# A change to a kernel

A Trainium2 kernel in Tile. Each change is traced through the code before it is run; then its result is given, and at the end why.

## The inputs

From the reference program:

~~~python
D_MODEL = 1024
BATCH = 1
SEQ = 1024
DEPTH = 1
CHUNK = 64
HEAD_DIM = 64
M_HEADS = 4
R_HEADS = 6
W_HEADS = 6
M_WIDTH = M_HEADS * HEAD_DIM
R_WIDTH = R_HEADS * HEAD_DIM
W_WIDTH = W_HEADS * HEAD_DIM
MIX_WIDTH = M_WIDTH + R_WIDTH + W_WIDTH
CONV_WIDTH = 4
W_LORA = 64
A_LORA = 64
G_LORA = 128
D_FF = -(-8 * D_MODEL // (3 * 256)) * 256
M_COLS = 4 * M_WIDTH + 2 * M_HEADS
R_COLS = 4 * R_WIDTH
W_COLS = 3 * W_WIDTH + W_LORA + A_LORA + G_LORA
P_COLS = M_COLS + R_COLS + W_COLS
RMS_EPS = 1e-6
HEAD_LN_EPS = 1e-5
RWKV_LN_EPS = 64e-5
ROPE_BASE = 10000.0
M_INIT = -1e30
kernel_name = "hybrid_mlstm_retention_rwkv7_trunk"
_first_inputs = setup_inputs
_narrow_inputs = setup_inputs
~~~

The reference program's inputs, by name, type and shape:

~~~text
x: float32 [1, 1024, 1024]
w_in: float32 [1, 1024, 3976]
ln1_g: float32 [1, 1024]
ln2_g: float32 [1, 1024]
lnf_g: float32 [1024]
m_conv: float32 [1, 4, 512]
m_b_i: float32 [1, 4]
m_b_f: float32 [1, 4]
m_ln_g: float32 [1, 256]
rw_mu: float32 [1, 1408]
rw_w0: float32 [1, 384]
rw_w_up: float32 [1, 64, 384]
rw_a0: float32 [1, 384]
rw_a_up: float32 [1, 64, 384]
rw_g_up: float32 [1, 128, 384]
rw_k_k: float32 [1, 384]
rw_k_a: float32 [1, 384]
rw_r_k: float32 [1, 384]
rw_ln_g: float32 [1, 384]
rw_ln_b: float32 [1, 384]
w_out: float32 [1, 1024, 1024]
w_gate: float32 [1, 1024, 2816]
w_up: float32 [1, 1024, 2816]
w_down: float32 [1, 2816, 1024]
~~~

## The kernel

This version passes the check below. Parts that the changes do not touch are left out, as marked.

~~~python
import math
from contextlib import ExitStack, nullcontext
from itertools import chain
import numpy as np
import concourse.bass as bass
import concourse.tile as tile
from concourse import mybir
from concourse._compat import with_exitstack
F32 = mybir.dt.float32
F32R = mybir.dt.float32r
AF = mybir.ActivationFunctionType
ALU = mybir.AluOpType
# ... lines 13 to 15 left out
P = 128
T = 1024
D = 1024
HF = 512
KT = 8
DH = 64
NC64 = 16
D_FF = 2816
FT = D_FF // P
# ... lines 25 to 45 left out
@with_exitstack
def trunk_kernel(ctx: ExitStack, tc: tile.TileContext, a: dict, out: bass.AP):
    nc = tc.nc
    V, S, G, PE, SY = nc.vector, nc.scalar, nc.gpsimd, nc.tensor, nc.sync
    const = ctx.enter_context(tc.tile_pool(name="const", bufs=1))
    act = ctx.enter_context(tc.tile_pool(name="act", bufs=4))
    dram = ctx.enter_context(tc.tile_pool(name="dram", bufs=1, space=DRAM))
    WRAW, WHL = 3, 4
    wp = ctx.enter_context(tc.tile_pool(name="wp", bufs=1))
    ev = ctx.enter_context(tc.tile_pool(name="ev", bufs=4))
    ps_a = ctx.enter_context(tc.tile_pool(name="ps_a", bufs=3, space=PSUM))
    ps_m = ctx.enter_context(tc.tile_pool(name="ps_m", bufs=3, space=PSUM))
    ps_c = ctx.enter_context(tc.tile_pool(name="ps_c", bufs=2, space=PSUM))
    def acc_tile():
        return ps_a.tile([P, HF], F32, name="acc", tag="acc")
    def misc_tile():
        return ps_m.tile([P, HF], F32, name="misc", tag="misc")
    def chain_tile():
        return ps_c.tile([P, HF], F32, name="chain", tag="chain")
    vec = const.tile([P, NVEC], F32, name="vec")
    SY.dma_start(out=vec, in_=a["vec"])
    def vc(name, i=0):
        lo = VEC[name][0] + i
        return vec[:, lo:lo + 1]
    def cc(name):
        lo, hi = CST[name]
        return cst[:, lo:hi]
    def split_hi(hi, src, scale=1.0):
# ... lines 74 to 84 stand in the diff
        split_hi(hi, raw)
        split_lo(lo, raw, hi, eng)
        return [(hi[:, j, :], lo[:, j, :]) for j in range(hi.shape[1])]
    def split_parts(parts, eng=None):
        return [w for p in parts for w in w_split(p, eng)]
    def load_w(src, eng=None):
        return split_parts([w_part(src[:, k:k + 4]) for k in (0, 4)], eng)
    def three(ps, w, xh, xl, ks=range(KT)):
        for k in ks:
            hi, lo = w[k]
            PE.matmul(ps, lhsT=hi, rhs=xh[:, k, :], start=(k == 0), stop=False)
            PE.matmul(ps, lhsT=hi, rhs=xl[:, k, :], start=False, stop=False)
            dense[0] = PE.matmul(ps, lhsT=lo, rhs=xh[:, k, :], start=False, stop=(k == KT - 1)).ins
    clock, events = [10.0], {}
# ... lines 99 to 104 stand in the diff
        live = [[0.0, None, g] for g in gens + sharing]
        holder = None
        while live:
            ready = [math.inf if (holder and s is not holder and s[2] in sharing) else
                     max(s[0], events.get(s[1], math.inf)) if s[1] else s[0] for s in live]
            clock[0] = max(clock[0], min(ready))
            s = next(s for s, r in zip(live, ready) if r <= clock[0])
            with nullcontext() if s[2] in sharing or dense[0] is None else tc.issue_after(dense[0]):
                got = next(s[2], None)
            if s is holder:
                holder = None
            if got is None:
                live.remove(s)
            elif isinstance(got, str):
                s[0], s[1] = clock[0], got
            else:
                clock[0] += got[0]
                s[0], s[1] = clock[0] + got[1], None
                if len(got) == 3:
                    holder = s
    QUARTERS = (range(0, 2), range(2, 4), range(4, 6), range(6, 8))
    PART, TOK = 6 * 0.23, 12 * 0.47e-3
    def rms_stats(pool, acc, ntt, tag, dst):
        ps = misc_tile()
        for t in range(ntt):
            for j, s in enumerate(acc):
                PE.matmul(ps[:, t:t + 1], lhsT=s[:, t * P:(t + 1) * P], rhs=ones1, start=(j == 0), stop=(j == len(acc) - 1))
        ms = pool.tile([P, KT], F32, name="ms", tag=f"ms{tag}")
# ... lines 133 to 138 left out
    two = (0, 1)
    ym_dram = [dram.tile([HF, 256], F32, name=f"ym_dram{h}", tag=f"ym_dram{h}") for h in two]
    yw_dram = [dram.tile([2, P, HF], F32, name=f"yw_dram{h}", tag=f"yw_dram{h}") for h in two]
    gate_dram = [dram.tile([6, P, HF], F32, name=f"gate_dram{h}", tag=f"gate_dram{h}") for h in two]
    add_dram = [dram.tile([3, P, HF], F32, name=f"add_dram{h}", tag=f"add_dram{h}") for h in two]
    mqk_dram = [dram.tile([4, P, HF], F32, name=f"mqk_dram{h}", tag=f"mqk_dram{h}") for h in two]
    v_dram = [dram.tile([HF, 2048], F32, name=f"v_dram{h}", tag=f"v_dram{h}") for h in two]
# ... lines 146 to 150 left out
    def rows_of(q):
        return slice(q * 64, (q + 1) * 64)
    big = ctx.enter_context(tc.tile_pool(name="big", bufs=2))
    ph1 = ctx.enter_context(ExitStack())
    sb = ph1.enter_context(tc.tile_pool(name="sb", bufs=1, reuse_waits="tile"))
    at = ph1.enter_context(tc.tile_pool(name="at", bufs=1, reuse_waits="tile"))
    NT = 9
    LAT, CHAIN, INV, ATT, NORM, MIX = (1.2, 1.6), 3.4, 28.0, 4.0, 4.0, 1.6
    def tmp(shape=None, name="t"):
        t = sb.tile([P, 520], F32, name=name, tag="t", bufs=NT)
        if shape is None:
            return t[:, 0:HF]
        n = int(np.prod(shape[1:]))
        v = t[:shape[0], 0:n]
        if len(shape) == 3:
            v = v.rearrange("p (a b) -> p a b", b=shape[2])
        return v
    def etmp(n=HF, name="e"):
        return ev.tile([P, 516], F32, name=name, tag="ev")[:, 0:n]
    xh, xl = zip(*([act.tile([P, KT, HF], F32R, name="act", tag="act") for _ in two] for _ in two))
    raw = [big.tile([P, KT, HF], F32, name="x_raw", tag="E") for _ in two]
    cst = const.tile([P, NCST], F32, name="cst")
    def load_x(h, k, n=2):
        SY.dma_start(out=raw[h][:, k:k + n], in_=a["xT"][:, k:k + n, h * HF:(h + 1) * HF])
# ... lines 175 to 183 left out
    SY.dma_start(out=cst, in_=a["cst"])
    first += [w_cm(2), [sb.tile([P, KT, P], F32, name="first_w", tag="kb")]]
    SY.dma_start(out=first[2][0], in_=a["w_cm"][5])
# ... lines 187 to 192 left out
    S.activation(ones1, neghalf[:, 0:1], AF.Copy, scale=-2.0)
# ... lines 194 to 199 left out
    hw0 = const.tile([P, 3], F32, name="hw0")
    V.tensor_scalar(hw0, vec[:, VEC["w0"][0]:VEC["w0"][1]], 0.5, None, ALU.mult)
    ha0 = const.tile([P, 3], F32, name="ha0")
    V.tensor_scalar(ha0, vec[:, VEC["a0"][0]:VEC["a0"][1]], 0.5, None, ALU.mult)
    up = sb.tile([P, 384], F32, name="up", tag="up")
    SY.dma_start(out=up, in_=a["wa_up"])
    sums = [[tmp(name="sqa") for _ in two] for _ in two]
    def split_x(h, k):
        xt, hi = raw[h][:, k, :], xh[h][:, k, :]
        S.activation(hi, xt, AF.Copy, scale=vc("ln1_g", k))
        V.scalar_tensor_tensor(xl[h][:, k, :], in0=xt, scalar=vc("ln1_g", k), in1=hi.bitcast(F32),
                               op0=ALU.mult, op1=ALU.subtract)
    def square_x(h, k):
        xt, acc = raw[h][:, k, :], sums[h][k % 2]
        sq = tmp(name="sq") if k > 1 else acc
# ... lines 215 to 229 left out
    def scale_x():
        h = len(scaled)
        scaled.append(h)
        rms_stats(sb, sums[h], 4, "a", rstd[:, 4 * h:4 * h + 4])
        ps = misc_tile()
        rms_expand(ps, rstd, 4 * h, 4)
        S.copy(out=RS[:, h * HF:(h + 1) * HF], in_=ps)
# ... lines 237 to 248 left out
    w_hi, w_lo = (sb.tile([P, KT, P], F32R, name="first_hl", tag="X", bufs=2) for _ in two)
# ... lines 250 to 252 left out
    def proj(*tiles, ws=None, between=iter(())):
        ws = ws or [load_w(a["w_cm"][idx], V) for idx, _ in tiles]
        for h in range(2):
            for (idx, done), w in zip(tiles, ws):
# ... lines 257 to 263 left out
                yield (PART, 0.0, True) if h == 0 or w is not ws[-1] else (PART, 0.0)
# ... lines 265 to 268 left out
    carries = sb.tile([P, 11], F32, name="carry", tag="carry")
    def shift_mix(idx, alloc_p, alloc_m, done):
        carry = carries[:, idx:idx + 1]
        def mix(h, ps):
# ... lines 273 to 281 left out
            S.activation(m, p[:, 1:HF + 1], AF.Copy, scale=omu[:, idx:idx + 1])
# ... lines 283 to 286 left out
    def take_wa(h, m):
        S.activation(m[0:64, :], m[0:64, :], AF.Tanh)
        wa.append(m)
    rkv = {}
    def rwkv_proj():
        rp = lambda: tmp((P, HF + 1), "rp")
        tiles = [shift_mix(0, rp, lambda: sb.tile([P, HF], F32, name="wa", tag="wa", bufs=2), take_wa)]
        for i in range(3):
            if i:
                yield f"taken{i - 1}"
            for n, j in (("r", 2), ("k", 5), ("v", 8)):
                def take(h, m, n=n, i=i):
                    rkv[n, i, h] = m
                    if n == "v":
                        signal(f"rkv{i}{h}", 1.5)
                tiles.append(shift_mix(j + i, rp, tmp, take))
            if i == 0:
                yield from proj(*tiles[:3], ws=first, between=x_steps())
                tiles = tiles[3:]
            for tile_ in tiles:
                yield from proj(tile_)
            tiles = []
    c3 = lambda z: z.rearrange("p (c t) -> p c t", t=64)
    hv, hv_E = {}, {}
    def rwkv_prep():
        for i in range(3):
            for h in range(2):
                yield f"rkv{i}{h}"
                if i:
                    yield f"chain{i - 1}{h}"
                yield from rwkv_half(i, h, *(rkv[n, i, h] for n in "rkv"))
    def rwkv_half(i, h, r, k, v):
        ch = slice(i * P, (i + 1) * P)
        pa = misc_tile()
        PE.matmul(pa, lhsT=up[64:128, ch], rhs=wa[h][64:128, :], start=True, stop=True)
        pw = misc_tile()
# ... lines 323 to 328 stand in the diff
        S.activation(t1, kk, AF.Square)
        pn = misc_tile()
        for t in range(4):
            PE.matmul(pn[:, 2 * t:2 * t + 2], lhsT=t1[:, t * P:(t + 1) * P], rhs=cc("ind"), start=True, stop=True)
        rn = sb.tile([P, 8], F32, name="rn", tag="rn")
        V.tensor_scalar(rn, pn[:, 0:8], 1e-24, None, ALU.max)
        G.tensor_tensor(rn, rn, neghalf[:, 0:8], ALU.pow)
        yield 2.6, 4.0
        S.activation(t1, th, AF.Identity, scale=hka[:, i:i + 1], bias=oka[:, i:i + 1])
        V.tensor_tensor(k, k, t1, ALU.mult)
        V.scalar_tensor_tensor(t1, in0=r, scalar=vc("r_k", i), in1=k, op0=ALU.mult, op1=ALU.mult)
        pb = misc_tile()
        PE.matmul(pb, lhsT=cc("bones"), rhs=t1, start=True, stop=True)
        V.tensor_tensor(t1, pb, v, ALU.mult)
        S.activation(t1, t1, AF.Identity, bias=vc("ln_b", i))
        SY.dma_start(out=add_dram[h][i], in_=t1)
        X = sb.tile([P, 8, 2, 64], F32, name="X", tag="X", bufs=2)
        pt = misc_tile()
        for t in range(4):
            PE.matmul(pt[:, t * P:(t + 1) * P], lhsT=v[:, t * P:(t + 1) * P], rhs=cc("center"), start=True, stop=True)
        p4 = pt.rearrange("p (t q d) -> p t q d", t=4, q=2)
        S.copy(out=X[64:128, 1::2, 0, :], in_=p4[64:128, :, 0, :])
# ... lines 351 to 358 stand in the diff
        er = tmp((P, 8, 65), "er")
        G.memset(er[:, :, 0:1], 1.0)
        S.activation(er[:, :, 1:65], c3(cs), AF.Exp, scale=-EDEC)
        ek = cs
        S.activation(ek, cs, AF.Exp, scale=EDEC)
        if h:
            signal(f"taken{i}", 3.0)
        yield 2.0, 6.0
        pe = misc_tile()
        for t in range(4):
            for q in range(2):
                PE.matmul(pe[rows_of(q), t * P:(t + 1) * P],
                          lhsT=rn[:, 2 * t + q:2 * t + q + 1].broadcast_to([P, 64]), rhs=ident,
                          start=True, stop=True)
        V.tensor_tensor(kk, kk, pe, ALU.mult)
        V.tensor_scalar(th, th, -0.5, -0.5, ALU.mult, ALU.add)
        V.tensor_tensor(th, th, kk, ALU.mult)
        E = big.tile([P, 8, 2, 256], F32, name="E", tag="E")
        kb = sb.tile([P, 8, 2, 64], F32, name="kb", tag="kb")
        for q in range(2):
            rows = rows_of(q)
            V.tensor_tensor(kb[rows, :, q, :], c3(th)[rows], c3(ek)[rows], ALU.mult)
            V.tensor_tensor(kb[rows, :, 1 - q, :], c3(k)[rows], c3(ek)[rows], ALU.mult)
            V.tensor_tensor(E[rows, :, q, 128:192], c3(kk)[rows], er[rows, :, 0:64], ALU.mult)
            G.tensor_tensor(E[rows, :, q, 192:256], c3(r)[rows], er[rows, :, 1:65], ALU.mult)
# ... lines 384 to 394 stand in the diff
                msk = cc("mask_k").unsqueeze(1).broadcast_to([P, 4, 64])
                V.tensor_tensor(E[orow, cs4, q, 192:256], g4[rows, :, 0:64], msk[rows], ALU.mult)
                V.tensor_tensor(E[orow, cs4, q, 128:192], g4[orow, :, 0:64], msk[orow], ALU.mult)
                V.tensor_tensor(E[:, cs4, q, 64:128], g4[:, :, 64:128],
                                cc("mask_r").unsqueeze(1).broadcast_to([P, 4, 64]), ALU.mult)
        dl = sb.tile([P, 8], F32, name="dl", tag="dl", bufs=3)
        G.tensor_copy(dl, er[:, :, 64])
        inv = rwkv_inverse_issue(i, h, E)
        hv_E[i, h] = E, inv
        signal(f"ab{i}{h}", 3.0)
        yield 2.2, 4.0
        V.tensor_tensor(kb, kb, er[:, :, 64:65].unsqueeze(3).broadcast_to([P, 8, 2, 64]), ALU.mult)
        for c0 in range(0, 8, 4):
            pt = misc_tile()
            for c in range(4):
                PE.transpose(out=pt[:, c * P:(c + 1) * P], in_=kb[:, c0 + c, :, :].rearrange("p a t -> p (a t)"),
                             identity=ident)
            S.copy(out=E[:, c0:c0 + 4, :, 0:64], in_=pt.rearrange("p (c q d) -> p c q d", c=4, q=2))
        hv[i, h] = dict(E=E, X=X, dl=dl)
        signal(f"prep{i}{h}", 1.0)
        yield 1.0, 1.0
    blk = lambda q, b: slice((1 - q) * 64 + b * 32, (1 - q) * 64 + b * 32 + 32)
    col = lambda b: slice(192 + b * 32, 224 + b * 32)
    lane = lambda g: slice(32 * g, 32 * g + 32)
    def rwkv_inverse_issue(i, h, E):
        ab_d = dram.tile([2, 2, 8, 32, 32], F32, name="ab_d", tag=f"ab_d{i}{h}")
        for q in range(2):
            for b in range(2):
                SY.dma_start(out=ab_d[b, q].rearrange("c s t -> s c t"), in_=E[blk(q, b), :, q, col(b)])
        return ab_d
    def rwkv_inverse():
        for i in range(3):
            for h in range(2):
                yield f"ab{i}{h}"
                E, ab_d = hv_E[i, h]
                MN = sb.tile([P, 32, 32], F32, name="MN", tag="MN")
                R = sb.tile([P, 8, 32], F32, name="R", tag="R")
                SY.dma_start(out=MN, in_=ab_d.rearrange("b q c s t -> (b q c) (s t)").unsqueeze(0).broadcast_to([4, 32, 1024]))
                SY.dma_start(out=R, in_=ab_d.rearrange("b q c (j g) t -> g (b q c) j t", g=4))
                yield 0.0, 11.0
                mf = MN.rearrange("p s t -> p (s t)")
                tv = ev.tile([P, 516], F32, name="rt", tag="ev")[:, 0:480].rearrange("p (s t) -> p s t", t=32)
                with late(V):
                    V.tensor_tensor(tv, mf[:, 34:34 + 15 * 66:66].unsqueeze(2).broadcast_to([P, 15, 32]), MN[:, 2:31:2], ALU.mult)
                V.tensor_tensor(MN[:, 1:30:2], MN[:, 1:30:2], tv, ALU.add)
                for u in range(1, 31, 2):
                    n, w = (u + 4) // 4, 31 - u
                    tv = sb.tile([P, 256], F32, name="rt", tag="tq", bufs=2)[:, 0:2 * n * w].rearrange("p (s j t) -> p s j t", j=2, t=w)
                    V.tensor_tensor(tv, R[:, 0:n, u:u + 2].unsqueeze(3).broadcast_to([P, n, 2, w]),
                                    MN[:, u:u + 2, u + 1:32].unsqueeze(1).broadcast_to([P, n, 2, w]), ALU.mult)
                    for j in range(2):
                        V.tensor_tensor(R[:, 0:n, u + 1:32], R[:, 0:n, u + 1:32], tv[:, :, j], ALU.add)
                yield 0.0, INV
                r_d = dram.tile([2, 2, 8, 32, 32], F32, name="r_d", tag=f"r_d{i}{h}")
                rf = R.rearrange("p s t -> p (s t)")
                for g in range(4):
                    G.memset(rf[lane(g), g::36], 1.0)
                SY.dma_start(out=r_d.rearrange("b q c (j g) t -> g (b q c) j t", g=4), in_=R)
                T11, Q = (sb.tile([P, 8, 32], F32, name="tq", tag="tq", bufs=2) for _ in two)
                for q in range(2):
                    for b in range(2):
                        SY.dma_start(out=E[blk(q, b), :, q, col(b)], in_=r_d[b, q].rearrange("c s t -> s c t"))
                yield 0.0, 9.0
# ... lines 458 to 463 stand in the diff
                    for q in range(2):
                        PE.matmul(q3[blk(q, 1), c, :], lhsT=E[blk(q, 0), c, q, col(1)], rhs=T11[blk(q, 0), c, :],
                                  start=True, stop=True)
                for q in range(2):
                    S.copy(out=Q[blk(q, 1)], in_=q3[blk(q, 1)])
                for c in range(8):
                    for q in range(2):
                        PE.matmul(r3[blk(q, 0), c, :], lhsT=Q[blk(q, 1), c, :], rhs=E[blk(q, 1), c, q, col(1)],
                                  start=True, stop=True)
                for q in range(2):
                    S.copy(out=E[blk(q, 0), :, q, col(1)], in_=r3[blk(q, 0)])
                signal(f"inv{i}{h}", 2.5)
                yield 1.7, 3.0
    def rwkv_chain():
        for i in range(3):
            yield from rwkv_chain_pair(i)
    def rwkv_chain_pair(i):
        st = None
        for h in range(2):
            yield f"inv{i}{h}"
            yield f"prep{i}{h}"
            E, X, dl = (hv[i, h][n] for n in ("E", "X", "dl"))
            for c in range(8):
                if c == 7 and h == 0:
                    yield f"prep{i}1"
                if c % 4 == 0:
                    if len(yws) > 1:
                        yield f"out{len(yws) - 2}"
                    yw = sb.tile([P, 4, 64], F32, name="yw", tag="yw", bufs=2)
                    var = sb.tile([P, 4], F32, name="yvar", tag="yvar", bufs=2)
                first, last = h == 0 and c == 0, h == 1 and c == 7
                if first:
                    st = sb.tile([P, 64], F32, name="st", tag="st", bufs=2)
                    G.memset(st, 0.0)
                    for q in range(2):
                        G.memset(X[rows_of(q), 0, q, :], 0.0)
                chn = chain_tile()
                pm = sb.tile([P, 64], F32, name="pm", tag="pm", bufs=2)
                for q in range(2):
                    PE.matmul(chn[rows_of(1 - q), 0:64], lhsT=E[:, c, q, 128:192], rhs=X[:, c, q, :],
# ... lines 504 to 506 left out
                for q in range(2):
                    PE.matmul(chn[rows_of(q), 64:128], lhsT=E[rows_of(1 - q), c, q, 192:256], rhs=pm[rows_of(1 - q), :],
                              start=False, stop=True, skip_group_check=True)
                for q in range(2):
                    d, o = rows_of(q), rows_of(1 - q)
                    PE.matmul(chn[o, 192:256], lhsT=E[d, c, q, 192:256], rhs=st[d, :], start=False, stop=False,
# ... lines 513 to 516 left out
                for q in range(2):
                    if not last:
                        PE.matmul(chn[rows_of(q), 128:192], lhsT=E[:, c, q, 0:64], rhs=X[:, c, q, :], start=False, stop=True,
                                  skip_group_check=True)
                for q in range(2):
                    PE.matmul(chn[rows_of(1 - q), 192:256], lhsT=E[:, c, q, 64:128], rhs=X[:, c, q, :], start=False, stop=True,
                              skip_group_check=True)
                if not last:
                    nX, n = (X, c + 1) if c < 7 else (hv[i, 1]["X"], 0)
                    nst = sb.tile([P, 64], F32, name="st", tag="st", bufs=2)
                    for q in range(2):
                        d = rows_of(q)
# ... lines 529 to 532 left out
                S.activation(sb.tile([P, 64], F32, name="ysq", tag="ysq"), chn[:, 192:256], AF.Square,
                             accum_out=var[:, c % 4:c % 4 + 1])
                if not last:
# ... lines 536 to 543 left out
    def rwkv_out():
        yield "gate"
        for i in range(3):
            for h in range(2):
                yield f"prep{i}{h}"
                for b in range(2):
                    n = 4 * i + 2 * h + b
                    sl = slice(b * 256, b * 256 + 256)
                    gate = lambda: sb.tile([P, 256], F32, name="gate", tag="gate", bufs=2)
# ... lines 553 to 562 left out
                    for c in range(4):
                        for q in range(2):
                            o = rows_of(1 - q)
                            PE.matmul(pt[rows_of(q), c * 64:(c + 1) * 64], lhsT=yw[o, c, :], rhs=ident[o, o], start=True, stop=True)
# ... lines 567 to 578 left out
    def rwkv_gate():
        gup = a_tile("gup")
        SY.dma_start(out=gup, in_=a["g_up"])
        def take(h, s):
            S.activation(s, s, AF.Tanh, scale=0.5)
            V.tensor_scalar(s, s, 0.5, 0.5, ALU.mult, ALU.add)
            for i in range(3):
                pg = misc_tile()
                PE.matmul(pg, lhsT=gup[:, i * P:(i + 1) * P], rhs=s, start=True, stop=True)
                for w in range(2):
                    g = etmp(name="g")
                    S.activation(g, pg, AF.Copy, scale=1.0 if w else vc("ln_g", i))
                    SY.dma_start(out=gate_dram[h][3 * w + i], in_=g)
        yield from proj(shift_mix(1, lambda: etmp(HF + 1, "gp"), lambda: etmp(name="sgl"), take))
        signal("gate", 5.0)
        yield 5.0, 0.0
    def mlstm_proj(j):
        carry = sb.tile([P, 3], F32, name="carry3", tag="carry3", bufs=2)
        def conv(h, ps):
# ... lines 598 to 606 left out
            S.activation(cv, p[:, 3:HF + 3], AF.Copy, scale=vc("conv", 4 * j + 3))
# ... lines 608 to 611 left out
            S.activation(th, cv, AF.Tanh, scale=0.5)
# ... lines 613 to 616 left out
    def tok_proj(g, ts=range(KT)):
        n = 264 if g == 0 else 256
        vh = {0: (0, 4), 5: (0, 4), 6: (0, 2)}.get(g)
        gc = {1: slice(0, 256), 6: slice(128, 256), 7: slice(0, 256)}.get(g)
        nv = vh[1] if vh else 0
        w = []
        for part in [w_part(a[f"w_tm{g}"][:, k:k + 2]) for k in range(0, KT, 2)]:
            if nv:
                heads = part[:, :, 0:64 * nv].rearrange("p k (h d) -> p k h d", d=64)
                mean = sb.tile([P, 2, nv], F32, name="wmean", tag="wmean", bufs=2)
# ... lines 627 to 630 left out
        for t in ts:
# ... lines 632 to 635 left out
                rot = at.tile([P, P], F32, name="rot", tag="rot", bufs=2)
                SY.dma_start(out=rot, in_=a["rot"][:, t, :])
            for k in range(KT):
                PE.matmul(o, lhsT=xh[h][:, k, sl], rhs=w[k][0], start=(k == 0), stop=False)
                PE.matmul(o, lhsT=xh[h][:, k, sl], rhs=w[k][1], start=False, stop=False)
                dense[0] = PE.matmul(o, lhsT=xl[h][:, k, sl], rhs=w[k][0], start=False, stop=(k == KT - 1)).ins
# ... lines 642 to 644 left out
            if g == 0:
                S.activation(vt, o[:, 0:256], AF.Copy, scale=rstd[:, t:t + 1])
                S.activation(GT[:, :, t, :], o[:, 256:264].rearrange("p (w h) -> p w h", h=4), AF.Copy, scale=rstd[:, t:t + 1])
            elif g in (2, 3, 4):
                v4, o4 = (z.rearrange("p (h x d) -> p h x d", x=2, d=32) for z in (vt, o))
                cs = rot.rearrange("p (w x d) -> p w x d", w=2, x=2)
# ... lines 651 to 654 left out
                for x in range(2):
                    V.scalar_tensor_tensor(b4[:, :, x, :], in0=o4[:, :, 1 - x, :], scalar=rstd[:, t:t + 1],
                                           in1=cs[:, 1, x:x + 1, :].broadcast_to([P, 4, 32]), op0=ALU.mult, op1=ALU.mult)
                G.tensor_tensor(v4, v4, b4, ALU.add)
            elif vh:
# ... lines 660 to 663 left out
            if gc:
                S.activation(vt[:, gc], o[:, gc], AF.Tanh, scale=rhalf[:, t:t + 1])
# ... lines 666 to 674 left out
        return at.tile([P, 384], F32, name=name, tag="a", bufs=11)[0:parts, 0:n]
    def mlstm_gates():
        lanes = [a_tile("gl", parts=32).rearrange("p (n t) -> p n t", n=3) for _ in two]
# ... lines 678 to 686 left out
        S.activation(t0, t0, AF.Ln, bias=1.0)
# ... lines 688 to 692 left out
        SY.dma_start(out=bl_d[0].unsqueeze(1), in_=t1[:, P - 1:P])
        SY.dma_start(out=bl_d[1].unsqueeze(1), in_=gf[:, P - 1:P])
# ... lines 695 to 702 left out
        SY.dma_start(out=mp_d.rearrange("(c h) -> h c", h=4), in_=mp[:, 0:8])
        mpl = at.tile([32, 1], F32, name="mpl", tag="mpl")
        SY.dma_start(out=mpl, in_=mp_d.unsqueeze(1))
# ... lines 706 to 710 left out
        SY.dma_start(out=g_d, in_=t1)
        V.tensor_tensor(gf, gf, t1, ALU.add)
        S.activation(gf, gf, AF.Exp, scale=-1.0)
        S.activation(gi, t1, AF.Exp, scale=-1.0, bias=mpl)
        S.activation(t0, gg, AF.Exp, bias=ng)
        V.tensor_scalar(t0, t0, 0.125, None, ALU.mult)
        dec = at.tile([32, 1], F32, name="dec", tag="dec")
        S.activation(dec, mpl, AF.Exp, bias=ng)
        d_d = dram.tile([32], F32, name="d_d", tag="d_d")
        SY.dma_start(out=d_d.unsqueeze(1), in_=dec)
        decr = at.tile([P, 8, 2], F32, name="decr", tag="decr")
        dfull = at.tile([P, 32], F32, name="dfull", tag="dfull")
        SY.dma_start(out=dfull, in_=d_d.unsqueeze(0).broadcast_to([P, 32]))
        dv = dfull.rearrange("r (c p q) -> r q c p", q=2, p=2)
        for q in range(2):
            S.copy(out=decr[rows_of(q)], in_=dv[rows_of(q), q])
        tok = at.tile([P, 4, 8, 4], F32, name="gtok", tag="gtok")
        pt = misc_tile()
        for w, z in enumerate((gg, gf, gi, t0)):
            PE.transpose(out=pt[:, w * 32:(w + 1) * 32], in_=z, identity=ident[0:32, 0:32])
        S.copy(out=tok, in_=pt[:, 0:P].rearrange("p (w c h) -> p w c h", w=4, c=8))
        mg.update(g_d=g_d, decr=decr, gs=tok[:, 0], emr=tok[:, 1], iw=tok[:, 2], sw=tok[:, 3])
    CS, RR = {}, {}
    def head_norm(y, n, eps, sq, gate):
        S.activation(sq, y, AF.Square)
        var = sb.tile([P, 8], F32, name="var", tag="var", bufs=2)[:, 0:n]
# ... lines 737 to 743 left out
    def chunk_of(c):
        return c // 4, slice((c % 4) * P, (c % 4) * P + P)
    def mlstm_load(c):
        h2, sl = chunk_of(c)
        qT, kT = (a_tile("mq", 256).rearrange("p (k t) -> p k t", k=2) for _ in two)
# ... lines 749 to 752 left out
        SY.dma_start(out=MV[:, :, 0:64], in_=v_dram[h2][sl, 0:256].rearrange("p (h d) -> p h d", d=64))
# ... lines 754 to 759 left out
    def mlstm_weights(c, ws):
        for q, w in enumerate(ws):
            G.tensor_tensor(w, w, cc("causal").unsqueeze(1).broadcast_to([P, 2, P]), ALU.add)
    def mlstm_exps(c, ws):
        for q, w in enumerate(ws):
            for p in range(2):
                hd = 2 * p + q
                S.activation(w[:, p, :], w[:, p, :], AF.Exp, scale=-1.0, bias=mg["gs"][:, c, hd:hd + 1])
    def mlstm_chunk(c, qT, kT, MV, ws):
        h2, sl = chunk_of(c)
        og = a_tile("og", 256)
        SY.dma_start(out=og, in_=v_dram[h2][sl, 256:512])
        hh = a_tile("hh", 260).rearrange("p (h d) -> p h d", h=4)
        scores = [misc_tile() for _ in two]
        for p in range(2):
            for q, pss in enumerate(scores):
                rows = rows_of(q)
                PE.matmul(pss[:, p * P:(p + 1) * P], lhsT=kT[rows, p, :], rhs=qT[rows, p, :], start=True, stop=True)
        for q, pss in enumerate(scores):
            rows = rows_of(q)
# ... lines 780 to 783 left out
            if c:
                for p in range(2):
                    PE.matmul(p4[:, 1, p, :], lhsT=qT[rows, p, :], rhs=CS["t"][rows, p, :], start=True, stop=True)
# ... lines 787 to 794 left out
        if c < KT - 1:
# ... lines 796 to 803 left out
            for p in range(2):
                for q in range(2):
                    PE.matmul(p3[rows_of(q), p, :], lhsT=ks[:, 2 * p + q, :], rhs=MV[:, 2 * p + q, :], start=True, stop=True)
# ... lines 807 to 824 left out
        SY.dma_start(out=ym_dram[h2][sl].rearrange("p (h d) -> p h d", d=64), in_=y)
    def ret_load(c):
        h2, sl = chunk_of(c)
        tiles = []
# ... lines 829 to 833 left out
    def ret_chunk(c, qt, kt, RV):
# ... lines 835 to 845 left out
        scores = [misc_tile() for _ in two]
        for p in range(3):
            for q, pss in enumerate(scores):
                rows = rows_of(q)
                PE.matmul(pss[:, p * P:(p + 1) * P], lhsT=kT[rows, p, :], rhs=qT[rows, p, :], start=True, stop=True)
        for q, pss in enumerate(scores):
            rows = rows_of(q)
# ... lines 853 to 857 left out
            if c:
                for p in range(3):
                    PE.matmul(p3[:, p, :], lhsT=qT[rows, p, :], rhs=RR["t"][rows, p, :], start=(p == 0), stop=False,
# ... lines 861 to 866 left out
        if c < KT - 1:
            pr = misc_tile()
            p3 = pr[:, 0:192].rearrange("p (a e) -> p a e", a=3)
            for p in range(3):
                for q in range(2):
                    hd = slice((2 * p + q) * 64, (2 * p + q) * 64 + 64)
                    PE.matmul(p3[rows_of(q), p, :], lhsT=kt[:, hd], rhs=RV[:, hd], start=True, stop=True)
# ... lines 874 to 884 left out
        SY.dma_start(out=rg, in_=v_dram[h2][sl, 1664:2048].rearrange("p (h d) -> p h d", d=64))
# ... lines 886 to 896 left out
    x2_dram = [dram.tile([KT, P, HF], F32, name=f"x2_dram{h}", tag=f"x2_dram{h}") for h in two]
    def norms():
        for h in range(2):
# ... lines 900 to 902 left out
            for t in range(0, 4, 2):
                ym = tmp((P, 2, 256), "ym")
                SY.dma_start(out=ym, in_=ym_dram[h][t * P:(t + 2) * P].rearrange("(t p) c -> p t c", p=P))
                yield 0.0, 4.0
                for k in range(2):
# ... lines 908 to 910 left out
                    sl = slice(t * P, (t + 2) * P)
                    S.activation(yh[:, k, sl], pt, AF.Copy, scale=vc("m_ln_g", k))
# ... lines 913 to 915 left out
            for i in range(2):
                yield f"out{4 * i + 2 * h + 1}"
                yw = tmp(name="ywt")
# ... lines 919 to 926 left out
    def out_tile(h, d, w, between=iter(()), after=None):
# ... lines 928 to 935 left out
        SY.dma_start(out=x2_dram[h][d], in_=r)
        def rest():
# ... lines 938 to 944 left out
            S.activation(x[:, d, :], r, AF.Copy, scale=vc("ln2_g", d))
        if after is None:
# ... lines 947 to 949 left out
    def load_residual(h):
        x2.append(big.tile([P, KT, HF], F32, name=f"x2_{h}", tag="E"))
        for d in range(KT):
            SY.dma_start(out=x2[h][:, d, :], in_=a["xT"][:, d, h * HF:(h + 1) * HF])
    def out_proj():
        yield "normed0"
        load_residual(0)
        for d in range(KT):
            w = load_w(a["w_out"][d])
            for n, _ in enumerate(out_tile(0, d, w)):
# ... lines 960 to 963 left out
    def second_norm(h, after=1):
# ... lines 965 to 972 left out
        S.copy(out=RS[:, h * HF:(h + 1) * HF], in_=pr)
    def fillers():
# ... lines 975 to 980 left out
        for n, got in enumerate(tok_proj(1)):
# ... lines 982 to 987 left out
        for h in range(2):
# ... lines 989 to 992 left out
            yT.append([act.tile([P, KT, HF], F32R, name="act", tag="act") for _ in two])
            signal(f"proj{h}", 5.0)
    def attention():
# ... lines 996 to 1005 left out
        for (name, cost, load, chunk, finish, store), start, ts in (
            (mlstm, "qkv_m", range(KT)), (ret, "qkv_r0", range(4)), (ret, "qkv_r1", range(4, KT)),
        ):
            yield start
            args, before = load(ts.start), None
            yield 0.0, 6.0
            weigh(ts.start, args)
            yield 0.0, 2.0
            exps(ts.start, args)
            for t in ts:
                y = chunk(t, *args)
                if t < ts.stop - 1:
                    args = load(t + 1)
                yield cost, ATT
                if t < ts.stop - 1:
                    weigh(t + 1, args)
                if store and before:
                    yield f"proj{t // 4}"
                    store(t - 1, *before)
                    yield 0.4, 0.0
                finish(t, *y)
                yield 0.0, NORM
                if t < ts.stop - 1:
                    exps(t + 1, args)
                before = y
                if t % 4 == 3:
                    if store:
                        yield 0.0, ATT
                        store(t, *y)
# ... lines 1035 to 1042 stand in the diff
        act2 = ph3.enter_context(tc.tile_pool(name="act2", bufs=3, reuse_waits="tile"))
        NPRE, AHEAD = 1, 3
        op = {}
        def act2_tile():
            return act2.tile([P, KT, HF], F32R, name="act2", tag="act2")
        def split(n, ks, src):
            hi, lo = op[n]
            split_hi(hi[:, ks, :], src)
            split_lo(lo[:, ks, :], src, hi[:, ks, :])
        def first_half():
            z0 = x2[0]
            for k in range(KT):
                split(1 + k // 4, k % 4, z0[:, k, :])
                if k % 2:
                    yield
        def second_half(d):
            z0, z1 = x2
            k = d % 4
            if d < 4:
                V.tensor_tensor(z0[:, k, :], z1[:, k, :], z0[:, k, :], ALU.subtract)
                split(5, k, z0[:, k, :])
                return
            G.tensor_tensor(z1[:, k, :], z1[:, d, :], z1[:, k, :], ALU.subtract)
            V.tensor_tensor(z0[:, k, :], z1[:, d, :], z0[:, k, :], ALU.subtract)
            split(3, k, z1[:, d, :])
            split(6, k, z0[:, k, :])
            G.tensor_tensor(z0[:, d, :], z0[:, k, :], z0[:, d, :], ALU.subtract)
        def product(ps, n, w, start, stop, between=iter(())):
# ... lines 1071 to 1082 left out
        a_dram = [dram.tile([P, FT, HF], F32, name=f"a_dram{h}", tag=f"a_dram{h}") for h in two]
        pre, direct = {}, {}
        DIRECT = range(FT - 4, FT)
        raws = (a["w_gate"], a["w_up"])
        state, silus = {}, []
        def wino(j, m):
            raw = {}
            def load():
                r = sb.tile([P, 4, HF], F32, name="rg", tag="rg", bufs=2)
                for i in two:
                    SY.dma_start(out=r[:, 2 * i:2 * i + 2, :], in_=raws[m][2 * j + i].rearrange("p (z k) c -> p z (k c)", z=2))
                raw.update({11: r[:, 0, :], 12: r[:, 1, :], 21: r[:, 2, :], 22: r[:, 3, :]})
            def split(z):
                return w_split(z.rearrange("p (k c) -> p k c", k=4))
            def sums():
                a11, a12, a21, a22 = (raw[z] for z in (11, 12, 21, 22))
                s1 = raw["s1"] = etmp(name="s1") if first == 1 else sb.tile([P, HF], F32, name="s1x", tag="s1x", bufs=2)
# ... lines 1100 to 1110 left out
            def prep(n):
                if n == first == 1:
                    load()
                a11, a12, a21, a22 = (raw[z] for z in (11, 12, 21, 22))
                if n == 5:
                    if first == 5:
                        return split(raw["s1"])
# ... lines 1118 to 1140 left out
            def mult(n, w):
                if n == order[0]:
                    if m == 0:
                        st["work"] = big.tile([P, KT, HF], F32, name="work", tag="E")
                    t = [st["work"][:, 4 * m + z, :] for z in range(4)]
                    st[m] = dict(zip(("s1", "s5", "v", "w"), t))
# ... lines 1147 to 1153 left out
                elif n == 5:
                    p["F"] = acc_tile()
                elif n in (6, 7, 4):
# ... lines 1157 to 1160 left out
                if n in (1, 5):
                    copy = S.copy(out=e[f"s{n}"], in_=ps)
                    with tc.issue_after(copy.ins):
# ... lines 1164 to 1166 left out
                elif n == 6:
# ... lines 1168 to 1172 left out
                elif n == 7:
# ... lines 1174 to 1182 left out
                elif n == 4:
# ... lines 1184 to 1188 left out
        GROUPS = (slice(0, 8), slice(8, 16), slice(16, FT))
        ah, fetched = {}, {}
        def fetch(h, f, n=4):
            r = fetched[h, f] = sb.tile([P, 4, HF], F32, name="rg", tag="rg", bufs=2)
            SY.dma_start(out=r[:, 0:n, :], in_=a_dram[h][:, f:f + n, :])
        def take(h, g, parts=None):
            gs = GROUPS[g]
            act_tile = lambda: act.tile([P, KT, HF], F32R, name="act", tag="act")
            if parts is None or parts.start == 0:
                ah[h, "t", g] = [new() for new in ((act_tile, act_tile), (act2_tile, act2_tile), (act2_tile, act_tile))[g]]
            hi, lo = ah[h, "t", g]
            for f in range(gs.start, gs.stop, 4)[parts or slice(None)]:
                here = [y for y in range(f, min(f + 4, gs.stop)) if h == 0 and y in DIRECT]
                n = min(4, gs.stop - f) - len(here)
                if n:
                    if (h, f) not in fetched:
                        fetch(h, f, n)
                    r = fetched.pop((h, f))
                parts = [(f + z, 2, r[:, z:z + 2, :]) for z in range(0, n, 2)] + [(y, 1, direct[y].unsqueeze(1)) for y in here]
                for y, m, src in parts:
                    o = slice(y - gs.start, y - gs.start + m)
                    split_hi(hi[:, o, :], src)
                    split_lo(lo[:, o, :], src, hi[:, o, :])
                    for z in range(m):
                        ah[h, y + z] = hi[:, o.start + z, :], lo[:, o.start + z, :]
        x3 = {}
        def final(h, sl, sqa):
            n = sl.stop - sl.start
            yield
            rs = sb.tile([P, 4], F32, name="rsc", tag="rsc", bufs=2)
            rms_stats(sb, sqa, n // P, "c", rs)
# ... lines 1220 to 1230 left out
        def down(h, d, sl):
            box = {}
            def mult(f0, w):
                if f0 == 0:
                    box["ps"] = chain_tile()
                    SY.dma_start(out=x3[h][:, d, sl], in_=x2_dram[h][d][:, sl])
                ps = box["ps"][:, 0:sl.stop - sl.start]
                for z, (hi, lo) in enumerate(w):
                    f = f0 + z
                    hi_a, lo_a = ah[h, f]
                    PE.matmul(ps, lhsT=hi, rhs=hi_a[:, sl], start=(f == 0), stop=False)
                    PE.matmul(ps, lhsT=hi, rhs=lo_a[:, sl], start=False, stop=False)
                    PE.matmul(ps, lhsT=lo, rhs=hi_a[:, sl], start=False, stop=(f == FT - 1))
                    if z % 2:
                        next(ends[0], None)
                if h == 0 and d == KT - 1 and f0 + 4 in (8, 16, 24):
                    take(1, f0 // 8)
                if f0 + 4 < FT:
                    return
                x = x3[h][:, d, sl]
                t = etmp(sl.stop - sl.start, "dn")
                V.tensor_tensor(t, ps, factor(h)[:, sl], ALU.mult)
                V.tensor_tensor(x, x, t, ALU.add)
                if d == 0:
                    sqa3[h] = sb.tile([P, HF], F32, name="sqa3", tag="pre", bufs=2 * NPRE)
                sqa = sqa3[h][:, sl]
                sq = etmp(sl.stop - sl.start, "sq3") if d else sqa
                S.activation(sq, x, AF.Square)
                if 0 < d < KT - 1:
                    V.tensor_tensor(sqa, sqa, sq, ALU.add)
                if d == KT - 1:
                    for _ in ends[0]:
# ... lines 1263 to 1269 stand in the diff
        hi0, lo0 = (act.tile([P, KT, HF], F32R, name="act", tag="act") for _ in two)
        t15, t15l, t6 = (act2_tile() for _ in range(3))
        op.update({1: (hi0[:, 0:4], lo0[:, 0:4]), 2: (hi0[:, 4:8], lo0[:, 4:8]), 5: (t15[:, 0:4], t15l[:, 0:4]),
                   3: (t15[:, 4:8], t15l[:, 4:8]), 6: (t6[:, 0:4], t6[:, 4:8])})
        w = load_w(a["w_out"][0])
        between = chain(second_norm(0, 4), first_half())
        held = []
        for d in range(KT):
            ahead = load_w(a["w_out"][d + 1]) if d < KT - 1 else None
            for _ in out_tile(1, d, w, between, held if d == KT - 1 else None):
                pass
            w = ahead
            if d in two:
                pairs[d][1]()
            if d == 2:
                second_half(0)
            if d > 1:
                second_half(d - 1)
        steps = second_norm(1, 4)
        t7, t4 = (act.tile([P, KT, HF], F32R, name="act", tag="act") for _ in two)
        op.update({7: (t7[:, 0:4], t7[:, 4:8]), 4: (t4[:, 0:4], t4[:, 4:8])})
        def last_operands():
            for z, n, k0 in ((x2[1], 7, 0), (x2[0], 4, 4)):
                for k in range(4):
                    split(n, k, z[:, k0 + k, :])
                    yield
        steps = chain(steps, last_operands())
        for j in range(NPRE):
            ws = [load_w(raw[2 * j]) for raw in raws]
            ps = []
            for m in two:
                ps.append(acc_tile())
                product(ps[m], 1, ws[m][0:4], True, True, steps)
                pre[j, m] = sb.tile([P, HF], F32, name="pre", tag="pre", bufs=2 * NPRE)
                copy = S.copy(out=pre[j, m], in_=ps[m])
                if j == m == 0:
                    with tc.issue_after(copy.ins):
                        held[0]()
                        second_half(KT - 1)
            g = etmp(name="g11")
            for m in two:
                product(ps[m], 2, ws[m][4:8], False, True, steps)
                if m == 0:
                    V.tensor_tensor(g, ps[m], factor(0), ALU.mult)
                    S.activation(g, g, AF.Silu)
                else:
                    V.tensor_tensor(g, g, ps[m], ALU.mult)
                    store(0, 2 * j, g)
        items = [item for pair, _ in pairs for item in pair]
        last = len(items)
        every = slice(0, HF)
        for h in two:
            for d in range(KT):
                parts = [every] if h == 0 or d < KT - 1 else [slice(0, 256), slice(256, HF)]
                for sl in parts:
                    items += down(h, d, sl)
        ready = []
        for i in range(len(items) + AHEAD):
            if i < len(items):
                ready.append(items[i][0]())
            i -= AHEAD
            if i < 0:
                continue
            items[i][1](ready[i])
# ... lines 1334 to 1343 stand in the diff
        for _ in ends[0]:
            pass
def _constants():
    f = np.float32
    c = np.zeros((P, NCST), f)
    def put(name, val):
        lo, hi = CST[name]
        c[:, lo:hi] = np.asarray(val, f).reshape(P, hi - lo)
    p = np.arange(P)
    put("ident", np.eye(P))
    put("bones", (p[:, None] // 64) == (p[None, :] // 64))
    put("ind", (p[:, None] // 64) == np.arange(2)[None, :])
    t = np.arange(64)
    put("mask_k", (p[:, None] % 64) < t[None, :])
    put("mask_r", (p[:, None] % 64) <= t[None, :])
    put("reset", np.broadcast_to((np.arange(128) % 64 != 0)[None, :], (P, P)))
    put("center", np.eye(P) - ((p[:, None] // 64) == (p[None, :] // 64)) / 64.0)
    put("causal", np.where(p[:, None] <= p[None, :], 0.0, 1e30))
    lg = np.log(1.0 - 2.0 ** (-5.0 - np.arange(6, dtype=np.float64)))
    put("qdec", np.exp((p[:, None] + 1.0) * lg[None, :]))
    put("kdec", np.exp(-(p[:, None] + 1.0) * lg[None, :]) * 0.125)
    put("cdec", np.exp(128.0 * lg)[2 * np.arange(3)[None, :] + p[:, None] // 64])
    theta = (1.0 / (f(10000.0) ** np.linspace(0.0, 1.0, 32, dtype=f))).astype(f)
    ang = np.arange(T, dtype=f)[:, None] * theta[None, :]
    cos, sin = np.cos(ang).astype(f), np.sin(ang).astype(f)
    rot = np.concatenate([cos, cos, -sin, sin], axis=1).reshape(KT, P, P).transpose(1, 0, 2)
    return c, np.ascontiguousarray(rot, f)
def _layout(inp):
    g = {k: np.asarray(v) for k, v in inp.items()}
# ... lines 1373 to 1389 left out
    for n in ("w_gate", "w_up"):
        ar[n] = np.ascontiguousarray(g[n][0].reshape(KT, P, FT, P).transpose(2, 1, 0, 3))
    ar["w_down"] = np.ascontiguousarray(g["w_down"][0].reshape(FT, P, KT, P).transpose(2, 1, 0, 3))
# ... lines 1393 to 1411 left out
def kernel(**inputs):
# ... lines 1413 to 1417 left out
    for name, v in ar.items():
# ... lines 1419 to 1425 left out
~~~

## The check

Each version is built for the chip and then run in the instruction-level simulator with its race detector on. The run must end, and the outputs must be finite and agree with the reference within bounds. A version can fail by a data race, a semaphore race, a deadlock, NaN or inf, wrong values, a read of memory that it has not written, or a refusal by the build. The simulator fills memory that was never written with NaN and refuses most reads of bytes that still belong to an earlier tile. Tile gives a tile its slot at its first write; tiles of one tag take their slots in the order in which the code first writes them, while other ready work may be reordered; a deadlock over slots is found when the kernel is built. The race detector takes semaphore waits and drains, with what follows from them, as order. Queue order serves between TensorE's matmuls and transposes, except in the row-tile case below; on another engine it does not order a compute instruction's write after an earlier compute instruction's read, whatever the distance. It also counts as data races, when nothing orders them, two engines on one PSUM bank and 32-partition quadrant, reads included; two matmuls from different row tiles of one tiling mode into one bank and quadrant; and two Pool instructions in which different Q7 cores both read or both write the same 16 partitions, the cores being counted from each operand's start partition. A wait on an engine's compute instruction covers its earlier compute instructions. Most reads of SBUF or PSUM bytes last written under another tensor's name are refused, padding included.

## Change 1, to the kernel above

~~~diff
--- before.py
+++ after.py
@@ -74,11 +74,12 @@
         S.activation(hi, src, AF.Copy, scale=scale)
     def split_lo(lo, src, hi, eng=None):
         (eng or V).tensor_tensor(lo, src, hi.bitcast(F32), ALU.subtract)
+    queue = [SY]
     def w_tile(k, n, name, dtype, bufs):
         return wp.tile([P, 528], dtype, name=name, tag=name, bufs=bufs)[:, 0:k * n].rearrange("p (k c) -> p k c", k=k)
     def w_part(src):
         raw = w_tile(*src.shape[1:], "wraw", F32, WRAW)
-        SY.dma_start(out=raw, in_=src)
+        queue[0].dma_start(out=raw, in_=src)
         return raw
     def w_split(raw, eng=None):
         hi, lo = (w_tile(*raw.shape[1:], n, F32R, WHL) for n in ("whi", "wlo"))
@@ -99,6 +100,12 @@
     def late(eng):
         return tc.issue_after(next(i for i in reversed(nc.cur_bb.bb.instructions) if i.engine == eng.engine))
     dense = [None]
+    def alternate(*rows):
+        prev = None
+        for pair in zip(*rows):
+            with nullcontext() if prev is None else tc.issue_after(prev):
+                for mm in pair:
+                    prev = mm().ins
     def signal(name, after=0.0):
         events[name] = clock[0] + after
     def weave(gens, sharing):
@@ -323,6 +330,8 @@
         PE.matmul(pw, lhsT=up[0:64, ch], rhs=wa[h][0:64, :], start=True, stop=True)
         th = tmp(name="th")
         S.activation(th, pa, AF.Tanh, scale=0.5, bias=ha0[:, i:i + 1])
+        cs = sb.tile([P, HF], F32, name="cs", tag="cs")
+        S.activation(cs, pw, AF.Tanh, scale=0.5, bias=hw0[:, i:i + 1])
         kk = tmp(name="kk")
         S.activation(kk, k, AF.Copy, scale=vc("k_k", i))
         t1 = tmp(name="t1")
@@ -351,8 +360,6 @@
         S.copy(out=X[0:64, 0::2, 1, :], in_=p4[0:64, :, 1, :])
         S.copy(out=X[64:128, 0::2, 0, :], in_=p4[0:64, :, 0, :])
         S.copy(out=X[0:64, 1::2, 1, :], in_=p4[64:128, :, 1, :])
-        cs = tmp(name="cs")
-        S.activation(cs, pw, AF.Tanh, scale=0.5, bias=hw0[:, i:i + 1])
         V.tensor_scalar(cs, cs, 0.5, 0.5, ALU.mult, ALU.add)
         for z in (slice(z, z + P) for z in range(0, HF, P)):
             V.tensor_tensor_scan(cs[:, z], data0=cc("reset"), data1=cs[:, z], initial=0.0, op0=ALU.mult, op1=ALU.add)
@@ -384,11 +391,9 @@
         yield 1.2, 7.0
         for c0 in range(0, 8, 4):
             grams = [misc_tile().rearrange("p (c x) -> p c x", c=4) for _ in two]
-            for c in range(4):
-                for q, g4 in enumerate(grams):
-                    rows = rows_of(q)
-                    PE.matmul(g4[:, c, :], lhsT=kb[rows, c0 + c, :, :].rearrange("p a t -> p (a t)"),
-                              rhs=E[rows, c0 + c, q, 128:256], start=True, stop=True)
+            gram = lambda q, c: PE.matmul(grams[q][:, c, :], lhsT=kb[rows_of(q), c0 + c, :, :].rearrange("p a t -> p (a t)"),
+                                          rhs=E[rows_of(q), c0 + c, q, 128:256], start=True, stop=True)
+            alternate(*([lambda q=q, c=c: gram(q, c) for c in range(4)] for q in two))
             for q, g4 in enumerate(grams):
                 rows, orow = rows_of(q), rows_of(1 - q)
                 cs4 = slice(c0, c0 + 4)
@@ -458,6 +463,7 @@
                 for q in range(2):
                     with late(V):
                         V.transpose(out=T11[blk(q, 0)], in_=E[blk(q, 0), :, q, col(0)])
+                yield 0.0, 1.5
                 pqr = misc_tile()
                 q3, r3 = (pqr[:, z:z + 256].rearrange("p (c t) -> p c t", c=8) for z in (0, 256))
                 for c in range(8):
@@ -1035,8 +1041,10 @@
                         yield 0.4, 0.0
                     before = None
                     signal(f"{name}{t // 4}", 3.0)
+    queue[0] = S
     weave([rwkv_chain(), rwkv_inverse(), rwkv_prep(), rwkv_out(), norms(), attention()],
           [rwkv_proj(), fillers(), out_proj()])
+    queue[0] = SY
     ph1.close()
     with ExitStack() as ph3:
         sb = ph3.enter_context(tc.tile_pool(name="sb3", bufs=1, reuse_waits="tile"))
@@ -1263,7 +1271,7 @@
                         pass
                     ends[0] = final(h, sl, [sqa, sq])
             return [(lambda f=f: w_split(w_part(a["w_down"][d][:, f:min(f + 4, FT)])), lambda w, f=f: mult(f, w))
-                    for f in range(0, FT, 4)]
+                    for f in ((0, 4, 8, 16, 12, 20) if (h, d) == (0, 0) else range(0, FT, 4))]
         ends = [iter(())]
         pairs = [wino(j, m) for j in range(FT // 2) for m in two]
         load_residual(1)
@@ -1334,10 +1342,9 @@
             ready[i] = None
             if i == last - 9:
                 fetch(0, 0)
-            if i in (last - 5, last - 4):
-                take(0, i - last + 5)
-            elif i in (last - 1, last + 1):
-                take(0, 2, slice((i - last + 1) // 2, (i - last + 1) // 2 + 1))
+            for n, (g, z) in {last - 5: (0, 0), last - 4: (1, 0), last - 1: (2, 0), last: (1, 1), last + 1: (2, 1)}.items():
+                if i == n:
+                    take(0, g, slice(z, z + 1) if g else None)
             if i == last - 1:
                 for h in two:
                     x3[h] = big.tile([P, KT, HF], F32, name="x3", tag="E")
~~~

### Trace

1. Hunks in order.
 a. `w_part` issues its DMA from `queue[0]`, initially SY. This touches tag `wraw` (3 slots of 528 fp32).
 b. `alternate` is new. It emits pairs of PE instructions, each pair after the first inside `tc.issue_after(prev)`.
 c. `cs` moves from tag `t` to tag `cs` in `sb` (1 slot, [128,512] fp32), and its Tanh from `pw` moves up.
 d. The old `cs` lines are removed.
 e. The gram matmuls go through `gram` and `alternate`, into two `misc` banks.
 f. `yield 0.0, 1.5` goes after the T11 transposes.
 g. `queue[0] = S` is set around the `weave` call, then reset to SY.
 h. `down` for (0,0) uses f order 0, 4, 8, 16, 12, 20.
 i. The `take` schedule is respread. Tags `rg`, `act` and `act2` are touched.

2. Hunks a and g. Is a weight load legal from ScalarE? The source is DRAM fp32 and the destination is `raw`, F32 in SBUF. There is no cast, accumulate or transpose. The Trainium skill's DMA page, "DMA: Bandwidth & Descriptors", makes plain copies from ACT ordinary HWDGE, and ties casts and accumulates to GpSimd. The operand is legal. A part `[128,4,128]` has 128 partitions outermost, so 16 engines and 8 partitions each, far below 65,535 descriptors.

3. Reuse of `wraw`. The fourth load takes slot 0, which `split_hi` read on S and `split_lo` read on V. With the DMA now issued from S, is the S read still ordered before the DMA write? Queue order on S would not give that. The overwrite belongs to a new tile of the same tag, whose release depends on all accessors, S and V alike, and Tile tracks engine, sequencer and DMA as separate processors. The wait is therefore generated rather than inherited from the queue. The RAW from the DMA to `split_hi` is again a tile dependency.
 Could S block itself? A load placed on S waits for splits of an older raw tile. In `load_w` those splits need only their own earlier load and free `whi`/`wlo` slots, which PE products release. Each points backwards in written order there, so no printed line there makes it a cycle.
 The switch back to SY comes after `weave` returns. Loads of phase 3 go on SY, with slot releases still tracked per tile.

4. Hunk b. Trace for two rows of four: the first pair is (q0,c0),(q1,c0) with `prev` None, so `nullcontext`. Then `prev` is the (q1,c0) instruction. The second pair is (q0,c1),(q1,c1), both after it. The last pair is c3. All edges run from later to earlier PE instructions. `issue_after` is evaluated before `prev` is reassigned, so no instruction waits on itself. Nesting inside the `issue_after(dense[0])` of `weave` already occurs in form with `late(V)` inside `rwkv_inverse`; both edges point back in time, so they are consistent.

5. Hunk e. Lambda binding: `q=q, c=c` are defaults, and `gram` reads `grams` and `c0` at call time, inside the same trip. Operands for c0=4, q=1, c=2: lhsT is `kb[64:128, 6]`, [64,128]; rhs is `E[64:128, 6, 1, 128:256]`, [64,128]; the output is bank 1, columns 256:384. These equal the old ones.
 Row tiles: q=0 uses rows 0:64 into bank grams[0] and q=1 uses rows 64:128 into grams[1]. Do two row tiles meet in one bank? No, since each gram tile is [P, HF] fp32, a whole 2 KiB bank. `start=True` for c=1 clears bits over the bank but not data, and nothing accumulates, so c=0 survives. The removed local `rows` is rebound by `rows, orow = ...` in the next loop.

6. Hunks c and d. Who writes `cs` before its first read? `S.activation(cs, pw, AF.Tanh, ...)` covers all 512 columns. `pw` is produced by the matmul just above, and `hw0` was written before. The later `V.tensor_scalar(cs, cs, ...)`, the scan, the two Exps and `c3(ek)[rows]` all read the same name. `ek = cs` is an alias, and its last printed read is the `kb` product.
 With one slot, the next half's `cs` is first written at the head of the next `rwkv_half`. `rwkv_prep` runs halves one after another, so that write follows the previous `kb` products in code. These depend on `kk`, `th`, `er` and `E`, none of which needs the new `cs`. No slot cycle follows.
 Tag `t` (9 slots) loses a user and gains nothing. `pw` used to occupy a `misc` bank across `yield 2.6, 4.0` and now frees before it, which only lowers pressure on the three banks.

7. Space for c. A slot of 512 fp32 adds 2048 bytes per partition in phase 1. The printed large tags give act 65,536, big 32,768, wp 23,232, ev 8,320, t 18,720, a 16,896, kb 4,096, X 8,192, MN 4,096 and wa 4,096, about 186 KB; constants and smaller tiles follow. The SBUF page of the Trainium skill gives about 208 KiB usable. `NCST`, `NVEC`, `RS`, `GT` and several other tiles are in omitted lines, so the total cannot be formed. The printed part leaves room, but this remains the one open risk of refusal.

8. Hunk f. What can change during the added yield? T11 is live in `tq` (2 slots), a tag only `rwkv_inverse` uses, and the generator is suspended. `pqr` is now allocated after the yield, so no bank is held across it. `rwkv_prep` may run on and write `E[:, ..., 0:64]`, disjoint from `col(0)` and `col(1)`, which are 192:256. The chain waits for `inv{i}{h}`, signalled later. Clock times shift, but events are still raised before their consumers proceed.

9. Hunk h. Accumulation for (0,0): f0=0 raises `start` at f=0; then f=4..11, 16..19, 12..15, 20, 21; `stop` is at f=21, the last matmul. The early return `f0 + 4 < FT` holds for 16 (20<22) and 12, and fails for 20 (24). All 22 f appear once, and weight and activation share f through the lambda default. The mid-loop `take(1, ...)` fires only at d=7, which keeps the natural order. Only fp32 rounding order differs.

10. Hunk i against h. After the mult of item i: last-5 takes group 0 (f 0..7); last-4 takes f 8; last-1 takes f 16; last takes f 12; last+1 takes f 20. Consumption: item last uses f 0, last+1 f 4, last+2 f 8, last+3 f 16, last+4 f 12, last+5 f 20. Is every `ah[0, f]` set before use? f 12..15 is set at last and used at last+4; f 20, 21 at last+1, used at last+5. Yes.
 Tile creation: (1,0) and (2,0) have `parts.start == 0` and create; (1,1) and (2,1) fetch `ah[h,"t",g]`. For group 1 at f=12, o is 4:6 and 6:8, the untouched half. The rebinding of `parts` inside the loop happens after the range was sliced.
 For f=16, `here` is 18, 19 and n=2, as before; for f=20, n=0 and no `r` is needed.

11. Slots for i. `rg` first writes now run 8, 16, 12 rather than 8, 12, 16; each fetched tile is consumed in the same `take`, so two slots suffice. The fetch of f 12 follows the SY load of `x3[0]` in code. Does that load wait for something behind the fetch? `x3[0]` takes the older E slot, the work tile of the pair before last by the printed alternation. Where `direct` lives is in omitted lines; 18 and 19 are read at last-1, before, and 20 and 21 keep their old place. The f 12 splits do not feed them. `act2` allocation order is still group 1 hi, lo, then group 2 hi. No cycle is found.

12. Weighing. No certain fault emerged. The riskiest new access is the ACT-queue weight load overwriting a `wraw` slot that ScalarE has just read; it closes on the release covering every accessor of the `raw` made by `w_tile(*src.shape[1:], "wraw", F32, WRAW)`. What is left is the 2 KiB of SBUF that cannot be summed and a possible build-time slot cycle from the reordering. The forecast is a pass.

Verdict before the run: it passes the check (chance of passing: 82 in 100).

### Result

The version passed the check. It also gave the right result on a Trainium2 chip.

## Why change 1 passed

A near version deadlocked:

~~~text
DeadlockException: Deadlock detected!
Tile t1_2396 (needed by I-2397, InstActivation from kernel.py::338) is waiting for a slot of tag 't' of pool 'sb' (bufs=9); all of that tag's slots are held by cs_2392, kk_2394, t_1296, t_1352, t_1396, t_1477, t_1543, t_1648, th_2390.
Tile gate_2431 (needed by I-2433, InstDMACopy from kernel.py::560) is waiting for a slot of tag 'gate' (without tag= or offset=, a tile's tag is its name) of pool 'sb' (bufs=2); all of that tag's slots are held by gate_1962, gate_1966.
[cut]
~~~

From that version to this one:

~~~diff
--- before.py
+++ after.py
@@ -331,5 +331,5 @@
         th = tmp(name="th")
         S.activation(th, pa, AF.Tanh, scale=0.5, bias=ha0[:, i:i + 1])
-        cs = tmp(name="cs")
+        cs = sb.tile([P, HF], F32, name="cs", tag="cs")
         S.activation(cs, pw, AF.Tanh, scale=0.5, bias=hw0[:, i:i + 1])
         kk = tmp(name="kk")
~~~

The tightest place is tag `t` of pool `sb`, with `NT = 9` slots. Before `t1` is written in `rwkv_half`, six `t` tiles are live, likely the r, k and v mixes of both halves that `shift_mix(j + i, rp, tmp, take)` makes. With `th`, `kk` and `t1` that is exactly nine. The old code asked for `cs` only after the last use of `t1`, the write to `add_dram`, so it could take that slot. This change moves the Tanh of `pw` ahead of `kk`, making `cs` overlap `t1`, and pays with `cs = sb.tile([P, HF], F32, name="cs", tag="cs")`. `er = tmp((P, 8, 65), "er")` can then follow `t1`.

The near version kept `cs = tmp(name="cs")` at the early place. Its message lists `th_2390`, `cs_2392`, `kk_2394` and six `t_` tiles as holders while `t1_2396` waits: ten tiles for nine slots. The `cs` and `kk` in it are read after `t1` is first written, so neither can be released. The waiting `gate` tile is likely a consequence. The rule, that a tile needs a free slot at its first write, is the stated check; the count comes from code and message.

The trace in hindsight. The forecast was right. Step 6 decided it: `cs` gets its own slot and "Tag `t` (9 slots) loses a user and gains nothing" is true. It never counted the nine holders, so it did not show why the early Tanh needs the new tag. One detail of step 6 is wrong without changing its conclusion: the `kb` products read `th`, `k` and `ek`, not `er` or `E`. Recounted: step 7's tiles sum to 185,952 bytes; step 10's takes precede their uses, f 12 set at `last` and used at `last` + 4. Step 7 rested partly on omitted sizes, and step 11's claim on which `E` slot `x3[0]` takes was a guess. The pass settles the doubts left open in step 12, the 2,048 extra bytes and a slot cycle from the reordering.

To carry over. When a change moves a tile's first write earlier in a tag whose slots are all in use, count the tiles live at each later first write of that tag while the moved tile is live, and check whether the moved tile still shares it.
